# A change to a kernel

A Trainium2 kernel in raw Bass. Each change is traced through the code before it is run; then its result is given, and at the end why.

## The inputs

From the reference program:

~~~python
D_MODEL = 1024
BATCH = 1
SEQ = 256
DEPTH = 2
CHUNK = 64
GDN_HEADS = 4
GDN_DK = 128
GDN_DV = 128
CONV_K = 4
GDN_QK = GDN_HEADS * GDN_DK
GDN_V = GDN_HEADS * GDN_DV
CONV_CH = 2 * GDN_QK + GDN_V
SWA_Q_HEADS = 8
SWA_KV_HEADS = 2
SWA_HEAD_DIM = 64
SWA_Q = SWA_Q_HEADS * SWA_HEAD_DIM
SWA_KV = SWA_KV_HEADS * SWA_HEAD_DIM
WINDOW = 128
WINDOW_CHUNKS = WINDOW // CHUNK
ROT_DIM = SWA_HEAD_DIM // 4
ROPE_THETA = 500000.0
D_FF = 3584
N_EXPERTS = 8
TOP_K = 2
EPS = 1e-6
IN_SPLITS = (GDN_QK, GDN_QK, GDN_V, GDN_V, GDN_HEADS, GDN_HEADS,
             SWA_Q, SWA_KV, SWA_KV, D_MODEL, D_MODEL)
IN_WIDTH = sum(IN_SPLITS)
kernel_name = "hybrid_gdn_swa_moe_block"
~~~

The reference program's inputs, by name, type and shape:

~~~text
x: float32 [1, 256, 1024]
c: float32 [1, 1024]
positions: int32 [1, 256]
ada_w: float32 [2, 1024, 6144]
ada_b: float32 [2, 6144]
norm_mix_w: float32 [2, 1024]
norm_ffn_w: float32 [2, 1024]
w_in: float32 [2, 1024, 4872]
conv_w: float32 [2, 4, 1536]
a_log: float32 [2, 4]
dt_bias: float32 [2, 4]
gdn_norm_w: float32 [2, 128]
sinks: float32 [2, 8]
w_a_out: float32 [2, 512, 1024]
w_b_out: float32 [2, 512, 1024]
w_mix_out: float32 [2, 1024, 1024]
ffn_w_gate: float32 [1, 1024, 3584]
ffn_w_up: float32 [1, 1024, 3584]
ffn_w_down: float32 [1, 3584, 1024]
router_w: float32 [1, 1024, 8]
router_b: float32 [1, 8]
moe_w_gate: float32 [1, 8, 1024, 3584]
moe_w_up: float32 [1, 8, 1024, 3584]
moe_w_down: float32 [1, 8, 3584, 1024]
final_norm_w: float32 [1024]
~~~

## The kernel

This version passes the check below. Parts that the changes do not touch are left out, as marked.

~~~python
import math
from contextlib import ExitStack
import numpy as np
import concourse.bass as bass
from concourse import mybir
F32 = mybir.dt.float32
F32R = mybir.dt.float32r
BF16 = mybir.dt.bfloat16
I32 = mybir.dt.int32
ALU = mybir.AluOpType
ACT = mybir.ActivationFunctionType
AX = mybir.AxisListType
P = 128
# ... lines 14 to 17 left out
def build_program(nc, x, c, positions, ada_w, ada_b, norm_mix_w, norm_ffn_w, w_in, conv_w, a_log,
# ... lines 19 to 21 left out
    T = x.shape[1]
    L = ada_w.shape[0]
    KO = D // P
    TB = T // P
    NCH = T // CHUNK
    H = a_log.shape[1]
# ... lines 28 to 44 left out
    RING = 6
    UW = 2048
# ... lines 47 to 95 left out
    u_of = {k: n for n, (k, _) in enumerate(units)}
    split_keys = [k for k, pe_ in units if pe_]
    s_of = {k: n for n, k in enumerate(split_keys)}
    U0, S0 = len(units), len(split_keys)
    MU = 6 * FC
    NS_MIX, NS_FFN, NS_MOE = 2, 3, 3
    buf_of, free_at, last_in, n_ffn = [], [], {}, 0
    for s, k in enumerate(split_keys):
        if k[0] in ("fg", "fu", "fd"):
            if n_ffn == 0:
                last_in[2] = split_keys.index(("wa", 0, 1))
            b, n_ffn = (2 - n_ffn) % NS_FFN, n_ffn + 1
        elif k == ("mix", L - 1, 1, 1):
            b, last_in[2] = 2, split_keys.index(("wa", L - 1, 1))
        else:
            b = s % NS_MIX
        buf_of.append(b)
        free_at.append(last_in[b] + 1 if b in last_in else None)
        last_in[b] = s
    assert not ada1 and U0 % RING == 0 and MU % RING == 0 and S0 % NS_MOE == 0 and MU % NS_MOE == 0
# ... lines 116 to 127 left out
    def unit_dram(key):
        kind, l = key[0], key[1]
        if kind == "ada":
            q, kh = key[2:]
            return k_rows(ada_w[l, kh * 512:(kh + 1) * 512, q * 512:(q + 1) * 512]), 4
        if kind == "qkvz":
            return k_rows(w_in[l, :, key[2] * 256:(key[2] + 1) * 256]), 8
        if kind == "swq":
            return k_rows(w_in[l, key[2] * 512:(key[2] + 1) * 512, C_SWA:C_SWA + 512]), 4
        if kind == "swkv":
            return k_rows(w_in[l, :, C_SWA + 512:C_SWA + 768]), 8
        if kind == "gate":
            return k_rows(w_in[l, :, C_GATE + key[2] * 256:C_GATE + (key[2] + 1) * 256]), 8
        if kind == "wa":
            return k_rows(w_a_out[l, :, key[2] * 512:(key[2] + 1) * 512]), 4
        if kind == "mix":
            cc, kh = key[2:]
# ... lines 145 to 151 left out
    with ctx:
        def sb(name, shape, dt=F32, where=ctx):
            return where.enter_context(nc.sbuf_tensor(name, shape, dt))
        def sem(name):
            return ctx.enter_context(nc.semaphore(name))
        ps = [ctx.enter_context(nc.psum_tensor(f"bank{b}", [P, 512], F32)) for b in range(8)]
# ... lines 158 to 165 stand in the diff
        ident = sb("ident", [P, P])
        ones = sb("ones", [P, P])
        incl_blk = sb("incl_blk", [P, P])
# ... lines 169 to 177 left out
        adac = sb("adac", [P, L, 48])
# ... lines 179 to 181 left out
        w_ba = sb("w_ba", [P, L, KO, 2 * H])
        w_router = sb("w_router", [P, KO, E])
        head_rows = sb("head_rows", [P, 3 * L * H])
        sink_rows = sb("sink_rows", [P, L, NQH])
# ... lines 186 to 188 left out
        ba = sb("ba", [P, TB, 8])
        gb = sb("gb", [P, 6, TB, H])
# ... lines 191 to 201 left out
        def wk(at, *shape):
            n = int(np.prod(shape))
            v = work[:, at:at + n]
            if len(shape) == 2:
                return v.rearrange("p (a b) -> p a b", a=shape[0])
            if len(shape) == 3:
                return v.rearrange("p (a b c) -> p a b c", a=shape[0], b=shape[1])
# ... lines 209 to 215 stand in the diff
        ang = wk(14860, 6, TB * 2 * HALF)
        invf = wk(15060, 2 * HALF)
        qkv = wk(0, 16, T)
# ... lines 219 to 238 left out
        X = wk(8192, TB * H, P)
        XT = wk(9216, TB * H, P)
# ... lines 241 to 253 left out
        w_hi.append(sb("w_hi2", [P, UW], F32R))
        w_lo.append(sb("w_lo2", [P, UW], F32R))
# ... lines 256 to 301 left out
        landed = [sem(f"landed{i}") for i in range(RING)]
        taken = sem("taken")
        hi_ready = sem("hi_ready")
        split_used = sem("split_used")
        x_in = sem("x_in")
        setup_in = sem("setup_in")
        setup_b = sem("setup_b")
# ... lines 309 to 319 left out
        setup_c = sem("late_params_in")
        ada_ps = sem("ada_cols_in_psum")
        ada_s = sem("ada_cols_ready")
        ssq = sem("square_sums")
        rstd_s = sem("rstd_ready")
        xn_s = sem("xn_ready")
        xnT = sem("xn_turned")
# ... lines 327 to 335 stand in the diff
        qkv_s = sem("qkvz_ready")
        sq_s = sem("qk_squares")
        l2_ps = sem("l2_in_psum")
        rinv_s = sem("rinv_ready")
        qkn_s = sem("qk_normed")
        beta_e = sem("beta_exp")
        beta_a = sem("beta_args")
# ... lines 343 to 373 left out
        sw_s = sem("swa_copied")
# ... lines 375 to 451 left out
        SETUP_B = 16 * (4 + TB)
        SETUP_C = 16 * 3
        landed_at, level = [], [0] * RING
        for u, (key, _) in enumerate(units):
# ... lines 456 to 470 left out
        def _(sp):
# ... lines 472 to 483 left out
            sp.dma_start(prm_b[L * 48 + KO:L * 48 + KO + L, :], gdn_norm_w).then_inc(setup_in, 16)
            def load(u):
                key = units[u][0]
                if u >= RING:
                    sp.wait_ge(taken, u - RING + 1)
# ... lines 489 to 491 left out
                if key[0] == "wb":
                    dst = ring[:, u % RING, :].rearrange("p (k n) -> p k n", k=4)
                    for g in range(G):
# ... lines 495 to 498 left out
                        ins.then_inc(landed[u % RING], 16)
                else:
                    src, k = unit_dram(key)
                    dst = ring[:, u % RING, :].rearrange("p (k n) -> p k n", k=k)
                    sp.dma_start(dst, src).then_inc(landed[u % RING], 16)
# ... lines 504 to 507 left out
            for u in range(RING, U0):
                load(u)
                if units[u][0] == ("qkvz", 0, 2):
                    for tb in range(TB):
                        sp.dma_start(pos_i[:, tb:tb + 1],
                                     positions[0, tb * P:(tb + 1) * P].unsqueeze(1)).then_inc(setup_b, 16)
                    sp.dma_start(w_ba[:, 0],
                                 k_rows(w_in[0, :, C_BA:C_BA + 8])).then_inc(setup_b, 16)
                    sp.dma_start(head_rows[:, 0:L * H],
                                 a_log.rearrange("l h -> (l h)").partition_broadcast(P)).then_inc(setup_b, 16)
                    sp.dma_start(head_rows[:, L * H:2 * L * H],
                                 dt_bias.rearrange("l h -> (l h)").partition_broadcast(P)).then_inc(setup_b, 16)
                    sp.dma_start(sink_rows[:].rearrange("p l h -> p (l h)"),
                                 sinks.rearrange("l h -> (l h)").partition_broadcast(P)).then_inc(setup_b, 16)
                if units[u][0] == ("fg", 2):
                    sp.dma_start(w_ba[:, 1],
                                 k_rows(w_in[1, :, C_BA:C_BA + 8])).then_inc(setup_c, 16)
                    sp.dma_start(w_router[:],
                                 k_rows(router_w[0])).then_inc(setup_c, 16)
                    sp.dma_start(rb_row[:], router_b[0].partition_broadcast(P)).then_inc(setup_c, 16)
            def expert_loads(item, e):
                for n, (kind, fc, half) in enumerate(moe_units):
                    sp.wait_ge(taken, U0 + n - RING + 1 + item * MU)
# ... lines 531 to 554 left out
        def _(pool):
            n_chain = [0]
            def link(ins):
                n_chain[0] += 1
                ins.then_inc(pool_c, 1)
                pool.wait_ge(pool_c, n_chain[0])
# ... lines 561 to 610 left out
            for l in range(L):
# ... lines 612 to 619 left out
                pool.tensor_tensor(x1, pr[0], pr[1], ALU.subtract)
                pool.tensor_tensor(x2, pr[2], pr[3], ALU.add).then_inc(rot_s, 1)
            pool.wait_ge(mix_s, 4 * L)
# ... lines 623 to 654 left out
        def _(act):
            n_chain = [0]
            def link(ins):
                n_chain[0] += 1
# ... lines 659 to 675 stand in the diff
                act.wait_ge(split_used, s_of[key] + 1)
            def norm(m, tmp, ready):
                act.activation(stat[:, 15:16], one_c[:], ACT.Sqrt)
# ... lines 679 to 685 left out
            def h_high(m, tmp):
                for kp in range(4):
                    act.wait_ge(hmod, 4 * m + kp + 1)
                    act.copy(hT_hi[:, 2 * kp:2 * kp + 2, :], tmp[:, 2 * kp:2 * kp + 2, :]).then_inc(h_hi_s, 1)
            act.wait_ge(cols_s, 1)
            act.activation(c_silu[:], cols[:, COL_C:COL_C + KO], ACT.Silu).then_inc(csil, 1)
            for l in range(L):
                norm(2 * l, f_tmp if l else m_tmp, [(xf_s, tb + 1) if l else (x_in, 16) for tb in range(TB)])
                if l == 0:
                    ahead(("qkvz", 0, 0), 0)
                h_high(2 * l, m_tmp)
# ... lines 697 to 705 left out
                for j in range(6):
                    ahead(("qkvz", l, j))
                    if j == 0:
                        act.activation(stat[:, 15:16], one_c[:], ACT.Silu)
                    product(("qkvz", l, j))
                    if j >= 2:
                        act.wait_ge(conv_s, 6 * l + j - 1)
                    act.copy(raw[j % 2][:, :, PAD:], ps[j % 2][:].rearrange("p (a b) -> p a b", a=2)).then_inc(raw_s, 1)
# ... lines 714 to 719 left out
                ahead(("swq", l, 1), 0)
                silu_of(5)
                product(("swq", l, 1))
                for tb in range(TB):
                    act.copy(a_qk[:, tb, 0:NQH, :].rearrange("p (j g) d -> p g j d", g=G),
                             ps[2 + tb][:].rearrange("p (g j d) -> p g j d", g=G, j=J)).then_inc(sw_s, 1)
                product(("swkv", l), 1)
                for tb in range(TB):
                    act.copy(a_qk[:, tb, NQH:NQH + G, :],
                             ps[tb][:, 0:P].rearrange("p (g d) -> p g d", g=G)).then_inc(sw_s, 1)
                    act.copy(a_v[:, tb, :], ps[tb][:, P:2 * P]).then_inc(sw_s, 1)
                ahead(("qkvz", l, 7), 0)
                act.preload_act_table_set("natural_log_exp_and_others")
                for j in range(4):
                    act.wait_ge(l2_ps, 4 * l + j + 1)
                    act.activation(rinv[:, 2 * j:2 * j + 2, :].rearrange("p a b -> p (a b)"), ps[4 + j][:],
                                   ACT.Ln, bias=eps_c[:, 0:1]).then_inc(ln_s, 1)
                act.wait_ge(ln_s, 4 * (l + 1))
                act.activation(rinv, rinv, ACT.Exp, scale=-0.5).then_inc(rinv_s, 1)
                act.wait_ge(beta_a, l + 1)
                act.activation(gb[:, 0], ba[:, :, 0:H], ACT.Exp, scale=-1.0)
                link(act.activation(gb[:, 4], gb[:, 3], ACT.Exp, scale=-1.0))
                if l == 0:
                    act.activation(head_rows[:, 2 * L * H:3 * L * H], head_rows[:, 0:L * H], ACT.Exp)
                act.activation(gb[:, 4], gb[:, 4], ACT.Ln, bias=one_c[:, 0:1]).then_inc(beta_e, 1)
                for j in (6, 7):
                    product(("qkvz", l, j), 0)
# ... lines 747 to 750 left out
                for t in (0, 1):
                    att(t)
                    act.copy(a_qT[:, 2 * t:2 * t + 2, :].rearrange("p a b -> p (a b)"),
                             ps[t % 4][:]).then_inc(att_a, 1)
                att(2)
                act.copy(a_kT, ps[2][:, 0:T]).then_inc(att_a, 1)
# ... lines 757 to 763 left out
                def turned_p(tb):
                    for n in range(2 * (tb + 1)):
                        t = T_TURN[tb] + n
                        att(t)
                        act.copy(a_pt[:, 4 * n:4 * n + 4, :].rearrange("p a b -> p (a b)"),
                                 ps[t % 4][:]).then_inc(att_a, 1)
                def out_high(tb):
                    for g in range(G):
# ... lines 772 to 774 left out
                        act.copy(ob_hi[rows, :, tb * P:(tb + 1) * P],
# ... lines 776 to 800 left out
                for n in range(4):
                    act.wait_ge(tok_ps, 4 * l + n + 1)
                    dst = (v_tok, k_tok)[n // 2][:, n % 2]
                    act.copy(dst.rearrange("p h d -> p (h d)"), ps[(6, 7, 4, 5)[n]][:]).then_inc(tok_s, 1)
                ahead(("gate", l, 7), 0)
                for n in range(NCH):
                    rows = slice((n % 2) * CHUNK, (n % 2 + 1) * CHUNK)
                    act.wait_ge(vn_ps, NCH * l + n + 1)
                    act.copy(v_new[rows].rearrange("p h d -> p (h d)"), ps[5][rows, :]).then_inc(vn_s, 1)
# ... lines 810 to 817 left out
                act.wait_ge(split_used, s_of[("gate", l, 7)] + 1)
# ... lines 819 to 830 left out
                act.copy(oa_hi[:], OT).then_inc(oa_h, 1)
                ahead(("wa", l, 1), 0)
                for cc in range(2):
                    ahead(("mix", l, cc, 0), 0)
                    act.wait_ge(y_sum_s, 2 * l + cc + 1)
                    act.copy(hT_hi[:, 4 * cc:4 * cc + 4, :], y_sum[:, 4 * cc:4 * cc + 4, :]).then_inc(y_hi_s, 1)
                ahead(("mix", l, 1, 1), 1)
                if l == 0:
# ... lines 839 to 846 left out
                    def f_high(i):
                        if i >= 2:
                            act.wait_ge(split_used, s_of[("fd", i - 2)] + 1)
                        act.wait_ge(fh_s, i + 1)
                        act.copy(f_hi[i % 2][:], f_h[:]).then_inc(fhh_s, 1)
# ... lines 852 to 862 left out
            def split(i, p):
                act.wait_ge(landed[p % RING],
                            16 * (MU // RING) * i + (level[p % RING] + 16 * (p // RING + 1)))
                act.wait_ge(split_used, MU * i + (S0 + p - NS_MOE + 1))
                act.copy(w_hi[MOE_BUF[p % NS_MOE]][:], ring[:, p % RING, :]).then_inc(hi_ready, 1)
            act.activation(stat[:, 15:16], one_c[:], ACT.Sqrt)
            split(0, 0)
            for tb in range(TB):
                act.wait_ge(mix_s, 4 * L - 3 + tb)
# ... lines 872 to 880 left out
            act.copy(e_tmp[:, 4:8, 0:P], ps[1][:].rearrange("p (k t) -> p k t", k=4)).then_inc(rawa_s, 1)
            for tb in range(TB):
                act.wait_ge(mix_s, 4 * L - 1 + tb)
# ... lines 884 to 894 left out
            act.copy(e_gt[:, 512:1024], ps[7][:]).then_inc(gt_s, 1)
            act.copy(stat[:, 9:10], one_c[:]).then_inc(ms_s, 1)
# ... lines 897 to 899 left out
            act.copy(xg_hi[:, 0:4, :], e_xf[:, 0:4, :]).then_inc(xgh0_s, 1)
            act.wait_ge(ga_s, 2)
            act.copy(xg_hi[:, 4:8, :], e_xf[:, 4:8, :]).then_inc(xgh_s, 1)
            def copy_y(i):
                act.wait_ge(yr_out, 16 * i + 16)
                act.wait_ge(split_used, S0 + MU * i)
                for n in range(2):
                    act.copy(e_y[:, n * 512:(n + 1) * 512], ps[6 + n][:]).then_inc(y_c, 1)
            def item(i, first=False, last=False):
                if not first:
                    copy_y(i)
                for p, (kind, fc, half) in enumerate(moe_units):
                    if p + 2 < MU or not last:
                        split(i, p + 2)
                    if kind == "g" and half == 1:
                        act.wait_ge(split_used, MU * i + (S0 + p + 1))
# ... lines 916 to 918 left out
                    if f is not None:
                        act.wait_ge(mt_ps, FC * i + (f + 2))
                        act.wait_ge(split_used, MU * i + (S0 + (mp[("d", f - 2, 1)] + 1 if f >= 2 else 0)))
                        act.copy(h_hi[f % 2][:].rearrange("p a b -> p (a b)"), ps[4][:]).then_inc(mhh_s, 1)
                    if (kind, fc, half) == ("d", FC - 2, 1) and not last:
                        act.wait_ge(ga_s, 2 * i + 4)
                        act.wait_ge(split_used, MU * i + (S0 + mp[("u", FC - 1, 1)] + 1))
                        act.copy(xg_hi[:], e_xf[:]).then_inc(xgh_s, 1)
# ... lines 927 to 944 left out
        def _(pe):
            def by_token(o, xh, xl, wh, wl, start, stop):
                pe.matmul(o, xh, wh, start=start, stop=False)
                pe.matmul(o, xh, wl, start=False, stop=False)
                return pe.matmul(o, xl, wh, start=False, stop=stop)
# ... lines 950 to 953 left out
            def parts(key, k):
                pe.wait_ge(taken, u_of[key] + 1)
                b = buf_of[s_of[key]]
                return (w_hi[b][:].rearrange("p (k n) -> p k n", k=k),
                        w_lo[b][:].rearrange("p (k n) -> p k n", k=k))
            def ada_piece(l, q, bank, begun=False):
                pe.wait_ge(taken, u_of[("ada", l, q, 1)] + 1)
# ... lines 961 to 965 left out
            def fed_rows(q, kh):
                u = u_of[("ada", 0, q, kh)]
                pe.wait_ge(landed[u % RING], landed_at[u])
# ... lines 969 to 976 left out
            def tokens(tb):
                return slice(tb * P, (tb + 1) * P)
# ... lines 979 to 982 left out
            def turn_raw(n):
                cc, tb = divmod(n, TB)
                pe.wait_ge(mix_s, 4 * L - 3 + n)
# ... lines 986 to 989 left out
            def turn_x(m, xn):
                pe.wait_ge(xn_s, 2 * m + 2)
                for kp in range(4):
                    for k in range(2):
                        for tb in range(TB):
                            ins = pe.transpose(ps[4 + kp][:, k * T + tb * P:k * T + (tb + 1) * P],
                                               xn[:, tb, (2 * kp + k) * P:(2 * kp + k + 1) * P], ident[:])
                    ins.then_inc(xnT, 1)
            def one_block(key, bank, t, m=None):
                wh, wl = parts(key, KO)
                for ko in range(KO):
                    if m is not None and t == 0 and ko % 2 == 0:
                        pe.wait_ge(h_s, 4 * m + ko // 2 + 1)
                    ins = by_channel(ps[bank][:, t * T:(t + 1) * T], wh[:, ko, t * P:(t + 1) * P],
                                     wl[:, ko, t * P:(t + 1) * P], hT_hi[:, ko, :], hT_lo[:, ko, :],
                                     ko == 0, ko == KO - 1)
                if t == 1:
                    ins.then_inc(split_used, 1)
            def two_blocks(key, bank, m=None):
                for t in range(2):
                    one_block(key, bank, t, m)
            def rising_blocks(key, bank, m):
                wh, wl = parts(key, KO)
                for ko in range(KO):
                    if ko % 2 == 0:
                        pe.wait_ge(h_s, 4 * m + ko // 2 + 1)
                    for t in range(2):
                        o = ps[bank][:, t * T:(t + 1) * T]
                        a, b = wh[:, ko, t * P:(t + 1) * P], wl[:, ko, t * P:(t + 1) * P]
                        pe.matmul(o, a, hT_hi[:, ko, :], start=ko == 0 and t == 0, stop=False, skip_group_check=True)
                        pe.matmul(o, a, hT_lo[:, ko, :], start=False, stop=False, skip_group_check=True)
                        ins = pe.matmul(o, b, hT_hi[:, ko, :], start=False, stop=ko == KO - 1, skip_group_check=True)
                ins.then_inc(split_used, 1)
# ... lines 1023 to 1030 left out
            pe.transpose(ps[0][:, 0:P], prm_a, ident[:])
            pe.transpose(ps[0][:, P:2 * P], prm_b, ident[:]).then_inc(prm_t, 1)
            for l in range(L):
# ... lines 1034 to 1042 left out
                else:
                    warm(4, 1)
                    pe.wait_ge(fold_s, 1)
                    for ko in range(KO):
                        ins = pe.matmul(ps[3][:, 0:E], ones[:], w_rs[:, ko, :], start=ko == 0, stop=ko == KO - 1)
# ... lines 1048 to 1059 stand in the diff
                if l == 0:
                    pe.wait_ge(ada_s, 1)
                for j in range(6):
                    if j >= 2:
                        pe.wait_ge(raw_s, 6 * l + j - 1)
                    if j:
# ... lines 1066 to 1082 stand in the diff
                        for kk in range(4):
                            ko = 4 * kh + kk
                            ins = by_token(ps[2 + tb][:], hT_hi[:, ko, tokens(tb)], hT_lo[:, ko, tokens(tb)],
                                           wh[:, kk, :], wl[:, kk, :], ko == 0, ko == KO - 1)
# ... lines 1087 to 1096 stand in the diff
                for j in (6, 7):
                    two_blocks(("qkvz", l, j), j - 4)
                def step(t):
                    if t >= 4:
                        att_freed(pe, l, t - 4)
# ... lines 1102 to 1107 stand in the diff
                        for tb in range(TB):
                            j = 2 * t + jj
                            ins = pe.transpose(b[:, jj * T + tb * P:jj * T + (tb + 1) * P],
                                               a_qk[:, tb, 2 * j:2 * j + 2, :].rearrange("p g d -> p (g d)"), ident[:])
# ... lines 1112 to 1114 left out
                for tb in range(TB):
                    ins = pe.transpose(b[:, tb * P:(tb + 1) * P],
                                       a_qk[:, tb, NQH:NQH + G, :].rearrange("p g d -> p (g d)"), ident[:])
                ins.then_inc(att_ps, 1)
                pe.wait_ge(att_a, NATT_A * l + 3)
                def scores(tb):
                    keys, per = P * (tb + 1), 4 // (tb + 1)
                    for n in range(NQH // per):
                        t = T_SCORE[tb] + n
                        b = step(t)
                        for m in range(per):
# ... lines 1126 to 1128 left out
                            ins = pe.matmul(b[:, m * keys:(m + 1) * keys], a_qT[rows, j, tokens(tb)],
                                            a_kT[rows, 0:keys], start=True, stop=True)
                        ins.then_inc(att_ps, 1)
                def turn_p(tb):
                    pe.wait_ge(pn_s, TB * l + tb + 1)
                    for n in range(2 * (tb + 1)):
                        b = step(T_TURN[tb] + n)
                        for m in range(4):
                            h, kb = divmod(4 * n + m, tb + 1)
                            ins = pe.transpose(b[:, m * P:(m + 1) * P], a_s[tb][:, h, tokens(kb)], ident[:])
# ... lines 1139 to 1235 left out
                def half_branch(name, cc, banks, xh, xl, half):
                    wh, wl = parts((name, l, cc), 4)
# ... lines 1238 to 1242 left out
                    if half == 1:
                        ins.then_inc(split_used, 1)
# ... lines 1245 to 1247 left out
                def gate_piece(i):
                    late, piece = divmod(i, 6)
                    t, third = divmod(piece, 3)
                    wh, wl = parts(("gate", l, 6 + late), KO)
# ... lines 1252 to 1257 left out
                    if piece == 5:
                        ins.then_inc(split_used, 1)
# ... lines 1260 to 1325 left out
                for kh in range(2):
                    pe.wait_ge(y_s, 2 * l + kh + 1)
                    for cc in range(2):
                        wh, wl = parts(("mix", l, cc, kh), 4)
# ... lines 1330 to 1339 left out
                        ins.then_inc(split_used, 1)
                        if kh == 0 and cc == 1:
                            gate_row(2 * l + 1, m_dg, (3, 1))
                if l == 0:
                    warm(20, 5)
                    turn_x(1, f_xn)
                    def f_down(i):
                        wh, wl = parts(("fd", i), 2)
# ... lines 1348 to 1357 left out
                        ins.then_inc(split_used, 1)
# ... lines 1359 to 1427 left out
            def item(i, first=False, last=False):
                for p, (kind, fc, half) in enumerate(moe_units):
                    b = MOE_BUF[p % NS_MOE]
                    pe.wait_ge(taken, MU * i + (U0 + p + 1))
                    if kind in "gu":
# ... lines 1433 to 1441 left out
                        wh, wl = (w[b][:].rearrange("p (k n) -> p k n", k=4) for w in (w_hi, w_lo))
                        bank = ps[2 * (fc % 2) + (kind == "u")]
# ... lines 1444 to 1447 left out
                    else:
# ... lines 1449 to 1454 left out
                        wh, wl = (w[b][:].rearrange("p (k n) -> p k n", k=2) for w in (w_hi, w_lo))
# ... lines 1456 to 1464 left out
                    ins.then_inc(split_used, 1)
# ... lines 1466 to 1475 left out
                    if p == mp[("g", 3 if first else 2, 0)]:
                        if last:
                            pe.wait_ge(pw_s, 1)
                            pe.wait_ge(ga_s, 2 * i + 2)
                            for tb in range(TB):
                                ins = pe.transpose(ps[5][:, tb * P:(tb + 1) * P], e_pw[:, tb, :], ident[:])
# ... lines 1482 to 1502 left out
            for k in range(4):
                hf, tb = divmod(k, 2)
                pe.wait_ge(yw_s, hf + 1)
                pe.matmul(ps[k][:], e_pwT[:, tokens(tb)], e_y[:, hf * 512:(hf + 1) * 512],
                          start=True, stop=True).then_inc(cb_ps, 1)
        @block.vector
        def _(dve):
# ... lines 1510 to 1514 left out
            def link(ins):
                dve.wait_ge(dve_c, mark(ins))
            def f32(t):
                return t.bitcast(F32)
            def wide(ap, shape, axis):
                return ap.unsqueeze(axis).to_broadcast(shape)
            done = [0]
            def take(u):
                key = units[u][0]
# ... lines 1524 to 1529 stand in the diff
                l, q, kh = key[1:]
                n = NQ * l + q
                acc = ada_acc[:, n % 2, :]
                dve.wait_ge(landed[u % RING], landed_at[u])
                if kh == 0 and n >= 2:
                    dve.wait_ge(ada_ps, n - 1)
                if kh == 1:
                    dve.wait_ge(taken, u_of[("ada", l, q, 0)] + 1)
                w = ring[:, u % RING, :].rearrange("p (k n) -> p k n", k=4)
                mine = 4 - FED if n < NQA else 4
                for kk in range(mine):
# ... lines 1541 to 1547 left out
                    else:
                        ins.then_inc(taken, 1)
# ... lines 1550 to 1553 left out
            def ahead(key, by=1):
                take_upto(u_of[split_keys[min(s_of[key] + by, S0 - 1)]])
            def product(key, by=1):
                ahead(key, by)
                dve.wait_ge(split_used, s_of[key] + 1)
# ... lines 1559 to 1564 left out
            def fold_router():
                dve.wait_ge(setup_c, SETUP_C)
                at_w = COL_NF + (L - 1) * KO
                link(dve.scalar_tensor_tensor(wsc3[:], adac[:, L - 1, 4 * KO:5 * KO], 1.0,
                                              cols[:, at_w:at_w + KO], ALU.add, ALU.mult))
                dve.tensor_tensor(w_rt[:], w_router[:], wide(wsc3[:], [P, KO, E], 2), ALU.mult)
                dve.tensor_tensor(w_rs[:], w_router[:], wide(adac[:, L - 1, 3 * KO:4 * KO], [P, KO, E], 2),
                                  ALU.mult).then_inc(fold_s, 1)
            def modulate(m, tmp, parts=True):
# ... lines 1574 to 1577 left out
                def low(kp):
                    dve.wait_ge(h_hi_s, 4 * m + kp + 1)
                    two = slice(2 * kp, 2 * kp + 2)
                    dve.tensor_tensor(hT_lo[:, two, :], tmp[:, two, :], f32(hT_hi[:, two, :]),
                                      ALU.subtract).then_inc(h_s, 1)
# ... lines 1583 to 1594 left out
            def gate_diag(n, l, v, dg):
                dve.tensor_tensor(dg, wide(ident[:], [P, KO, P], 1),
                                  wide(adac[:, l, v * KO:(v + 1) * KO], [P, KO, P], 2), ALU.mult).then_inc(gtd_s, 1)
# ... lines 1598 to 1606 left out
            def rotary_angles():
                dve.wait_ge(setup_b, SETUP_B)
# ... lines 1609 to 1629 left out
            def ada_columns(l, bank, q0, q1):
                dve.wait_ge(ada_ps, NQ * l + q1)
                dve.tensor_tensor(adac[:, l, 4 * q0:4 * q1], ps[bank][:, 4 * q0:4 * q1],
# ... lines 1633 to 1635 left out
            def low(i, p):
                dve.wait_ge(hi_ready, MU * i + (S0 + p + 1))
                b = MOE_BUF[p % NS_MOE]
                dve.tensor_tensor(w_lo[b][:], ring[:, p % RING, :], f32(w_hi[b][:]), ALU.subtract).then_inc(taken, 1)
            take_upto(u_of[("ada", 0, 1, 0)])
            norm(0, m_xn)
            take_upto(u_of[("ada", 0, NQA - 1, 1)])
            for l in range(L):
                if l == 0:
                    ahead(("qkvz", 0, 0), 0)
# ... lines 1646 to 1649 left out
                modulate(2 * l, m_tmp)
                if l == L - 1:
                    dve.wait_ge(bias_ps, 1)
                    dve.tensor_tensor(rb2[:], rb_row[:], ps[3][:, 0:E], ALU.add)
                ahead(("qkvz", l, 0), 1)
                dve.memset(raw[0][:, :, 0:PAD], 0.0)
# ... lines 1656 to 1674 stand in the diff
                    at = [0, 0]
                    for tap in range(CTAPS):
                        for t in range(2):
                            cc = COL_CONV + l * CTAPS * 12 + tap * 12 + 2 * j + t
# ... lines 1679 to 1682 left out
                                dve.wait_ge(dve_c, at[t])
                                ins = dve.scalar_tensor_tensor(cv[j % 2][:, t, :], src, cols[:, cc:cc + 1],
                                                               cv[j % 2][:, t, :], ALU.mult, ALU.add)
                            if tap == CTAPS - 1 and t == 1:
# ... lines 1687 to 1692 stand in the diff
                dve.tensor_tensor(kT, kT, rinv[:, 4:8, :], ALU.mult).then_inc(qkn_s, 1)
                dve.wait_ge(beta_e, l + 1)
                link(dve.tensor_scalar(gb[:, 0], gb[:, 0], 1.0, None, ALU.add))
                dve.reciprocal(gb[:, 1], gb[:, 0])
                link(dve.scalar_tensor_tensor(gb[:, 2], gb[:, 2], 0.0, gb[:, 4], ALU.max, ALU.add))
                link(dve.scalar_tensor_tensor(gb[:, 5], gb[:, 2], -1.0,
                                              wide(head_rows[:, (2 * L + l) * H:(2 * L + l + 1) * H], [P, TB, H], 1),
# ... lines 1700 to 1702 left out
                for rows, mask, src in ((g_rows[0], ident, 1), (g_rows[1], after_blk, 5), (g_rows[2], incl_blk, 5)):
                    for tb in range(TB):
                        ins = dve.tensor_tensor(rows[:, tb, :].rearrange("p (h c) -> p h c", h=H),
                                                wide(mask[:], [P, H, P], 1),
                                                wide(gb[:, src, tb, :], [P, H, P], 2), ALU.mult)
                ins.then_inc(grow_s, 1)
                def evacuate(tb):
                    keys, per = P * (tb + 1), 4 // (tb + 1)
                    am, sm = (am0, am1)[tb], smax[:, tb]
                    for n in range(NQH // per):
                        t = T_SCORE[tb] + n
                        dve.wait_ge(att_ps, NTASK * l + t + 1)
                        dve.scalar_tensor_tensor(a_s[tb][:, n * per:(n + 1) * per, :],
                                                 ps[t % 4][:].rearrange("p (h k) -> p h k", h=per), float(DH) ** -0.5,
                                                 wide(am[:], [P, per, keys], 1), ALU.mult, ALU.add).then_inc(att_d, 1)
# ... lines 1718 to 1720 left out
                    dve.tensor_tensor(sm[:, 3, :], sink_rows[:, l, :], sm[:, 1, :], ALU.subtract)
                    dve.tensor_scalar(sm[:, 0, :], sm[:, 1, :], -1.0, None, ALU.mult).then_inc(mx_s, 1)
                def divide(tb):
# ... lines 1724 to 1727 left out
                    dve.tensor_tensor(a_s[tb], a_s[tb], wide(sm[:, 2, :], [P, NQH, P * (tb + 1)], 2),
                                      ALU.mult).then_inc(pn_s, 1)
                def out_low(tb):
                    for g in range(G):
                        rows = slice(g * DH, (g + 1) * DH)
                        dve.wait_ge(obh_s, 4 * l + 2 * tb + g + 1)
                        dve.tensor_tensor(ob_lo[rows, :, tb * P:(tb + 1) * P],
                                          ps[(T_PV[tb] + g) % 4][rows, :].rearrange("p (j q) -> p j q", j=J),
                                          f32(ob_hi[rows, :, tb * P:(tb + 1) * P]), ALU.subtract).then_inc(att_d, 1)
# ... lines 1737 to 1769 left out
                dve.tensor_tensor(X, eye, U, ALU.subtract).then_inc(inv0, 1)
                ahead(("gate", l, 1), 0)
                for lev in range(1, 6):
                    for tb in range(TB):
# ... lines 1774 to 1777 left out
                        dve.tensor_tensor(U[:, heads, :], ps[4 + tb][:].rearrange("p (h c) -> p h c", h=H),
                                          wide(lev_mask[:, lev, :], [P, H, P], 1), ALU.mult).then_inc(u_s, 1)
# ... lines 1780 to 1787 left out
                    for tb in range(TB):
                        heads = slice(tb * H, (tb + 1) * H)
                        dve.wait_ge(xu_ps, 10 * l + 2 * (lev - 1) + tb + 1)
                        to, bank = (X, 6 + tb) if lev < 5 else (XT, 2 + tb)
                        dve.tensor_tensor(to[:, heads, :], to[:, heads, :],
                                          ps[bank][:].rearrange("p (h c) -> p h c", h=H),
                                          ALU.subtract).then_inc(xx_s, 1)
                ahead(("gate", l, 7), 0)
                for n in range(NCH):
                    tb, par = divmod(n, 2)
                    rows = slice(par * CHUNK, (par + 1) * CHUNK)
                    if n:
                        dve.wait_ge(ks_ps, 3 * l + n)
                        dve.tensor_tensor(resid[rows].rearrange("p h d -> p (h d)"),
                                          v_tok[rows, tb].rearrange("p h d -> p (h d)"), ps[4][rows, :],
                                          ALU.subtract).then_inc(res_s, 1)
# ... lines 1804 to 1831 left out
                dve.tensor_tensor(oa_lo[:], OT, f32(oa_hi[:]), ALU.subtract).then_inc(oa_s, 1)
# ... lines 1833 to 1835 left out
                for cc in range(2):
# ... lines 1837 to 1844 left out
                    dve.tensor_tensor(hT_lo[:, half, :], y_sum[:, half, :], f32(hT_hi[:, half, :]),
                                      ALU.subtract).then_inc(y_s, 1)
# ... lines 1847 to 1873 left out
                if l == 0:
                    norm(1, f_xn)
                    modulate(1, f_tmp)
                    for i in range(2 * FC):
# ... lines 1878 to 1885 left out
                        dve.tensor_tensor(f_lo[i % 2][:], f_h[:], f32(f_hi[i % 2][:]), ALU.subtract).then_inc(fhl_s, 1)
# ... lines 1887 to 1936 left out
            dve.tensor_tensor(lg[:, 8, :, 0:1], top2, top1, ALU.subtract).then_inc(lg_s, 1)
# ... lines 1938 to 1976 left out
            def slot_indices(n, bank):
                dve.wait_ge(ix_ps, n)
                dve.tensor_copy(rows_f[:, 4:8], ps[bank][:, 0:4]).then_inc(rowc_s, 1)
# ... lines 1980 to 2034 left out
            dve.tensor_tensor(xg_lo[:, 0:4, :], e_xf[:, 0:4, :], f32(xg_hi[:, 0:4, :]), ALU.subtract).then_inc(xg0_s, 1)
            gathered(1, 2, 3)
            dve.wait_ge(xgh_s, 1)
            dve.tensor_tensor(xg_lo[:, 4:8, :], e_xf[:, 4:8, :], f32(xg_hi[:, 4:8, :]), ALU.subtract).then_inc(xg_s, 1)
            def item(i, first=False, last=False):
                for p, (kind, fc, half) in enumerate(moe_units):
# ... lines 2041 to 2065 left out
                    if kind == "u" and half == 1:
                        dve.wait_ge(ms_s, FC * i + (fc + 2))
                        dve.wait_ge(split_used, MU * i + (S0 + p + 1))
# ... lines 2069 to 2072 left out
                    if f is not None:
                        dve.wait_ge(mhh_s, FC * i + (f + 1))
                        dve.tensor_tensor(h_lo[f % 2][:].rearrange("p a b -> p (a b)"), ps[4][:],
                                          f32(h_hi[f % 2][:]).rearrange("p a b -> p (a b)"),
                                          ALU.subtract).then_inc(mhl_s, 1)
# ... lines 2078 to 2093 left out
                    if at == ("d", FC - 2, 1) and not last:
                        dve.wait_ge(xgh_s, i + 2)
                        dve.tensor_tensor(xg_lo[:], e_xf[:], f32(xg_hi[:]), ALU.subtract).then_inc(xg_s, 1)
# ... lines 2097 to 2109 left out
            for hf in range(2):
                cs = slice(hf * 512, (hf + 1) * 512)
                if hf:
                    dve.wait_ge(split_used, MU * end + (S0 + MU))
# ... lines 2114 to 2151 left out
~~~

## The check

Each version is built for the chip and then run in the instruction-level simulator with its race detector on. The run must end, and the outputs must be finite and agree with the reference within bounds. A version can fail by a data race, a semaphore race, a deadlock, NaN or inf, wrong values, a read of memory that it has not written, or a refusal by the build. The simulator fills memory that was never written with NaN and refuses most reads of bytes that still belong to an earlier tile. The race detector takes semaphore waits and drains, with what follows from them, as order. Queue order serves between TensorE's matmuls and transposes, except in the row-tile case below; on another engine it does not order a compute instruction's write after an earlier compute instruction's read, whatever the distance. It also counts as data races, when nothing orders them, two engines on one PSUM bank and 32-partition quadrant, reads included; two matmuls from different row tiles of one tiling mode into one bank and quadrant; and two Pool instructions in which different Q7 cores both read or both write the same 16 partitions, the cores being counted from each operand's start partition. A wait on an engine's compute instruction covers its earlier compute instructions. Most reads of SBUF or PSUM bytes last written under another tensor's name are refused, padding included.

## Change 1, to the kernel above

~~~diff
--- before.py
+++ after.py
@@ -158,8 +158,10 @@
         h_rows = nc.dram_tensor("h_rows", (T, D), F32, kind="Internal").ap()
         y_rows = nc.dram_tensor("y_rows", (2 * T + P, D), F32, kind="Internal").ap()
         ring = sb("ring", [P, RING, UW])
-        w_hi = [sb(f"w_hi{i}", [P, UW], F32R) for i in range(NS_MIX)]
-        w_lo = [sb(f"w_lo{i}", [P, UW], F32R) for i in range(NS_MIX)]
+        wide_hi = [sb(f"w_hi{i}", [P, UW + KO * 2 * H], F32R) for i in range(NS_MIX)]
+        wide_lo = [sb(f"w_lo{i}", [P, UW + KO * 2 * H], F32R) for i in range(NS_MIX)]
+        w_hi = [t[:, 0:UW] for t in wide_hi]
+        w_lo = [t[:, 0:UW] for t in wide_lo]
         xs = sb("xs", [P, TB, D])
         hT_hi = sb("hT_hi", [P, KO, T], F32R)
         hT_lo = sb("hT_lo", [P, KO, T], F32R)
@@ -209,7 +211,6 @@
             return v
         m_xn = wk(0, TB, D)
         m_tmp = wk(8192, KO, T)
-        ba_rows = wk(10240, T)
         prm_a = wk(14400, P)
         prm_b = wk(14528, P)
         pos_i = wk(14848, 2 * TB)[:, 0:TB].bitcast(I32)
@@ -327,9 +328,6 @@
         hmod = sem("h_modulated")
         h_hi_s = sem("h_hi_ready")
         h_s = sem("h_ready")
-        bar_ps = sem("ba_rows_in_psum")
-        bar_s = sem("ba_rows_ready")
-        ba_ps = sem("ba_in_psum")
         ba_s = sem("ba_copied")
         raw_s = sem("raw_ready")
         conv_s = sem("conv_done")
@@ -659,17 +657,25 @@
                 ins.then_inc(act_c, 1)
                 act.wait_ge(act_c, n_chain[0])
             done = [0]
-            def hi(u_wait, ring_slot, buf, free):
+            def hi(u_wait, ring_slot, buf, free, ba_of=None):
                 act.wait_ge(landed[ring_slot], u_wait)
                 if free is not None:
                     act.wait_ge(split_used, free)
-                act.copy(w_hi[buf][:], ring[:, ring_slot, :]).then_inc(hi_ready, 1)
+                if ba_of is None:
+                    act.copy(w_hi[buf][:], ring[:, ring_slot, :]).then_inc(hi_ready, 1)
+                else:
+                    both = wide_hi[buf][:].rearrange("p (k n) -> p k n", k=KO)
+                    act.wait_ge(setup_c if ba_of else setup_b, SETUP_C if ba_of else SETUP_B)
+                    act.copy(both[:, :, 2 * P:2 * P + 2 * H], w_ba[:, ba_of])
+                    act.copy(both[:, :, 0:2 * P],
+                             ring[:, ring_slot, :].rearrange("p (k n) -> p k n", k=KO)).then_inc(hi_ready, 1)
             def ahead(key, by=1):
                 upto = min(s_of[key] + by, S0 - 1)
                 while done[0] <= upto:
                     s = done[0]
                     u = u_of[split_keys[s]]
-                    hi(landed_at[u], u % RING, buf_of[s], free_at[s])
+                    hi(landed_at[u], u % RING, buf_of[s], free_at[s],
+                       split_keys[s][1] if split_keys[s][0] == "swkv" else None)
                     done[0] += 1
             def product(key, by=1):
                 ahead(key, by)
@@ -1048,12 +1054,6 @@
                     ins.then_inc(bias_ps, 1)
                     warm(16, 1)
                     turn_x(2 * l, m_xn)
-                def narrow(w, bank):
-                    pe.wait_ge(setup_c if l else setup_b, SETUP_C if l else SETUP_B)
-                    for ko in range(KO):
-                        ins = pe.matmul(ps[bank][0:2 * H, 0:T], w[:, ko, :], m_tmp[:, ko, :],
-                                        start=ko == 0, stop=ko == KO - 1)
-                    ins.then_inc(bar_ps, 1)
                 def l2(j):
                     pe.wait_ge(sq_s, 4 * l + j + 1)
                     pe.matmul(ps[4 + j][:], ones[:], sq[j % 2], start=True, stop=True).then_inc(l2_ps, 1)
@@ -1066,17 +1066,8 @@
                         two_blocks(("qkvz", l, j), j % 2)
                     else:
                         rising_blocks(("qkvz", l, 0), 0, 2 * l)
-                    if j == 0:
-                        narrow(w_ba[:, l], 2)
-                    if j == 1:
-                        pe.wait_ge(bar_s, l + 1)
-                        for tb in range(TB):
-                            ins = pe.transpose(ps[2][:, 8 * tb:8 * tb + 8], ba_rows[0:2 * H, tokens(tb)],
-                                               ident[0:2 * H, 0:2 * H])
-                        ins.then_inc(ba_ps, 1)
                     if j >= 3:
                         l2(j - 3)
-                pe.wait_ge(ba_s, l + 1)
                 for kh in range(2):
                     wh, wl = parts(("swq", l, kh), 4)
                     for tb in range(TB):
@@ -1087,10 +1078,12 @@
                     ins.then_inc(split_used, 1)
                 l2(3)
                 pe.wait_ge(raw_s, 6 * (l + 1))
-                wh, wl = parts(("swkv", l), KO)
+                pe.wait_ge(taken, u_of[("swkv", l)] + 1)
+                wh, wl = (w[buf_of[s_of[("swkv", l)]]][:].rearrange("p (k n) -> p k n", k=KO)
+                          for w in (wide_hi, wide_lo))
                 for tb in range(TB):
                     for ko in range(KO):
-                        ins = by_token(ps[tb][:, 0:2 * P], hT_hi[:, ko, tokens(tb)], hT_lo[:, ko, tokens(tb)],
+                        ins = by_token(ps[tb][:, 0:2 * P + 2 * H], hT_hi[:, ko, tokens(tb)], hT_lo[:, ko, tokens(tb)],
                                        wh[:, ko, :], wl[:, ko, :], ko == 0, ko == KO - 1)
                 ins.then_inc(split_used, 1)
                 pe.wait_ge(sw_s, 6 * l + 2)
@@ -1102,6 +1095,7 @@
                     return ps[t % 4]
                 pe.wait_ge(rot_s, l + 1)
                 pe.wait_ge(sw_s, 6 * (l + 1))
+                pe.wait_ge(ba_s, l + 1)
                 for t in (0, 1):
                     b = step(t)
                     for jj in range(2):
@@ -1524,6 +1518,13 @@
                 if key[0] != "ada":
                     s = s_of[key]
                     dve.wait_ge(hi_ready, s + 1)
+                    if key[0] == "swkv":
+                        high, low = (w[buf_of[s]][:].rearrange("p (k n) -> p k n", k=KO) for w in (wide_hi, wide_lo))
+                        dve.tensor_tensor(low[:, :, 2 * P:2 * P + 2 * H], w_ba[:, key[1]],
+                                          f32(high[:, :, 2 * P:2 * P + 2 * H]), ALU.subtract)
+                        dve.tensor_tensor(low[:, :, 0:2 * P], ring[:, u % RING, :].rearrange("p (k n) -> p k n", k=KO),
+                                          f32(high[:, :, 0:2 * P]), ALU.subtract).then_inc(taken, 1)
+                        return
                     dve.tensor_tensor(w_lo[buf_of[s]][:], ring[:, u % RING, :], f32(w_hi[buf_of[s]][:]),
                                       ALU.subtract).then_inc(taken, 1)
                     return
@@ -1656,19 +1657,8 @@
                 link(dve.memset(raw[1][:, :, 0:PAD], 0.0))
                 for j in range(6):
                     ahead(("qkvz", l, j), 1)
-                    if j == 0:
-                        dve.wait_ge(bar_ps, l + 1)
-                        dve.tensor_copy(ba_rows[0:2 * H, :], ps[2][0:2 * H, 0:T]).then_inc(bar_s, 1)
                     if l == 0 and j == 1:
                         rotary_angles()
-                    if j == 2:
-                        dve.wait_ge(ba_ps, l + 1)
-                        dve.tensor_copy(ba[:].rearrange("p t n -> p (t n)"), ps[2][:, 0:16]).then_inc(ba_s, 1)
-                        dve.wait_ge(ba_s, l + 1)
-                        link(dve.tensor_tensor(gb[:, 2], ba[:, :, H:2 * H],
-                                               wide(head_rows[:, (L + l) * H:(L + l + 1) * H], [P, TB, H], 1), ALU.add))
-                        dve.scalar_tensor_tensor(gb[:, 3], gb[:, 2], -1.0, gb[:, 2], ALU.mult,
-                                                 ALU.max).then_inc(beta_a, 1)
                     dve.wait_ge(raw_s, 6 * l + j + 1)
                     if j >= 2:
                         dve.wait_ge(qkv_s, 8 * l + j - 1)
@@ -1687,6 +1677,15 @@
                                 ins.then_inc(conv_s, 1)
                             else:
                                 at[t] = mark(ins)
+                ahead(("qkvz", l, 6), 0)
+                dve.wait_ge(split_used, s_of[("swkv", l)] + 1)
+                for tb in range(TB):
+                    ins = dve.tensor_copy(ba[:, tb, :], ps[tb][:, 2 * P:2 * P + 2 * H])
+                ins.then_inc(ba_s, 1)
+                dve.wait_ge(ba_s, l + 1)
+                link(dve.tensor_tensor(gb[:, 2], ba[:, :, H:2 * H],
+                                       wide(head_rows[:, (L + l) * H:(L + l + 1) * H], [P, TB, H], 1), ALU.add))
+                dve.scalar_tensor_tensor(gb[:, 3], gb[:, 2], -1.0, gb[:, 2], ALU.mult, ALU.max).then_inc(beta_a, 1)
                 ahead(("qkvz", l, 7), 0)
                 dve.wait_ge(rinv_s, l + 1)
                 dve.scalar_tensor_tensor(qT, qT, float(DK) ** -0.5, rinv[:, 0:4, :], ALU.mult, ALU.mult)
~~~

### Trace

1. The diff hunk by hunk.
 - Allocation: `wide_hi`/`wide_lo`, [P, 2048+64], replace the first two `w_hi`/`w_lo`; `w_hi`, `w_lo` become slices 0:2048.
 - `ba_rows` (work 10240, T columns) and the semaphores `bar_ps`, `bar_s`, `ba_ps` go.
 - ScalarE `hi` gains `ba_of`: for swkv it copies `w_ba[:, l]` into columns 256:264 of each 264-wide row, then the ring unit into 0:256. `ahead` passes the layer.
 - TensorE: `narrow`, the small transposes and the wait on `ba_s` before swq go; the swkv matmul widens to 264 columns of `ps[0]`, `ps[1]`; a `ba_s` wait appears before the attention steps.
 - VectorE `take`: two subtracts for swkv.
 - VectorE: the `ba_rows` and `ba` copies leave the conv loop; after it come a wait on swkv's `split_used`, copies of `ps[tb][:, 256:264]` into `ba`, then `gb[:, 2]`, `gb[:, 3]` and `beta_a`.

2. Shapes and space. KO = 1024/128 = 8 and H = 4, so KO·2·H = 64 and the row is 2112 = 8 × 264. The view "p (k n)" with k=8 has n = 2P + 2H = 264, and all columns are covered by the two copies. Growth is 4 buffers × 256 B = 1 KiB per partition; no total can be formed from the printed lines. The PSUM output is 264 fp32 = 1056 B, inside a 2 KiB bank. `ps[2]` in the old code held `ba`; it is now free for swq.

3. Who writes the new operands before their first read? `w_ba[:, 0]` comes with `setup_b`, `w_ba[:, 1]` with `setup_c`. ScalarE waits for SETUP_B or SETUP_C before its copy. VectorE's subtract reads `w_ba` and high after `hi_ready >= s+1`; that increment sits on the second ScalarE copy, and a wait on an engine's compute instruction covers its earlier compute instructions; ScalarE had passed its own wait on SETUP_B or SETUP_C before that copy, so the DMA's arrival follows too. `taken` sits on the second VectorE subtract and covers the first for TensorE. Closed.

4. Can the tail columns be overwritten while read? Ordinary units use columns 0:2048 of the same tensor; swkv's view also spans 0:2112. Reuse goes by `free_at`: `hi` waits on `split_used` before the first write into the buffer, and VectorE follows `hi_ready`. Closed for both halves.

5. Does the moved `ba_s` wait deadlock? VectorE finishes conv j=5, then `ahead(("qkvz", l, 6), 0)`. The printed TensorE order is qkvz 0..5, swq 0, swq 1, swkv, qkvz 6, 7. `split_used` is incremented once per product and waited on as `s_of[key] + 1`, so the split order is the same and qkvz 6 is swkv's successor. For l=0, with qkvz 0 at s=0, swq 1 is s=7, swkv s=8, qkvz 6 s=9. VectorE's take of s=9 waits for `hi_ready >= 10`; ScalarE supplies that in `product(("swkv", l), 1)`, whose `ahead` reaches s=9, needing `free_at` = swq 1's product (`split_used >= 8`). TensorE swq 1 needs only `taken` of earlier units. TensorE swkv waits `raw_s` 6 and `sq_s` 4, which do not wait for `ba`, as far as printed. Then VectorE waits `split_used >= 9` and `ba_s` is reached. ScalarE's `beta_a` wait comes after its swkv copies. No cycle shows.

6. Who reads `ps[0]` and `ps[1]` after swkv? ScalarE:
 `product(("swkv", l), 1)`
 `act.copy(a_qk[:, tb, NQH:NQH + G, :]..., ps[tb][:, 0:P]...)`
 `act.copy(a_v[:, tb, :], ps[tb][:, P:2 * P]).then_inc(sw_s, 1)`
 and VectorE:
 `dve.wait_ge(split_used, s_of[("swkv", l)] + 1)`
 `ins = dve.tensor_copy(ba[:, tb, :], ps[tb][:, 2 * P:2 * P + 2 * H])`.
 Both engines are released by the same value, `split_used >= 9` at l=0. tb=0: ScalarE reads bank 0 columns 0:128 and 128:256 on all 128 partitions; VectorE reads bank 0 columns 256:264 on all 128 partitions. tb=1: the same on bank 1. The columns differ, but bank and quadrants are the same. By the Trainium skill's PSUM page, two engines on one bank and quadrant collide, ScalarE read against VectorE read at disjoint columns included, and the hardware does not arbitrate.

7. Is there an order from elsewhere? Question one: does VectorE's `hi_ready` wait cover the ScalarE copies? The last one it waits for is s=9, issued inside `product(("swkv", l), 1)` by `ahead`, before the copies. The next ScalarE `hi` after the copies is qkvz 7 (s=10), in `ahead(("qkvz", l, 7), 0)`; VectorE takes that only after its own `ba` copies and `beta_a`. Question two: does VectorE wait on `sw_s`? Not in the printed stretch from the conv loop to the copies, which is whole. Question three: does ScalarE wait on `ba_s` between the product and its copies? Those lines are printed without a gap; its first later wait tied to `ba` is `beta_a`, after the copies. Neither direction is ordered.

8. The other uses of those banks. The TensorE attention steps, which reuse banks 0..3, wait on `sw_s` 6(l+1) and now on `ba_s`, so TensorE writes follow both readers. qkvz 6 and 7 write banks 2 and 3 after `sw_s >= 6l+2`. These close. The `gb` chain waits on `ba_s` before reading `ba`, and `head_rows` follows the `setup_b` wait of `rotary_angles`.

9. Values. b and a were formed from fp32 `m_tmp` with `w_ba`; now they come from the hi/lo split of both through three products, the precision of the swkv columns. Column order H, 2H is kept. No wrong value appears here.

10. Weighing. The one fault is that ScalarE and VectorE read banks 0 and 1 after the same `split_used` value with nothing between them, in each layer. It does not depend on a hidden line, since the unit order follows from the printed TensorE sequence and the `split_used` counts. The forecast is a data race reported as a PSUM bank conflict at layer 0's swkv evacuation.

Verdict before the run: it fails with a data race (chance of passing: 4 in 100).

### Result

The version failed with a data race.

~~~text
PsumBankConflict: PSUM bank conflict (core 0): Activation READ(bank0) and the earlier DVE READ(bank0) both use PSUM bank 0, partitions 0-31, and nothing orders them: the earlier instruction is DVE instruction #128 and engine Activation is only synchronized with DVE instructions through #122.
Prior Instruction I-10681 : DVE TensorCopy wait:S[split_used]>=9 out=[dt.float32@ba_set:[[16, 128], [1, 8]]] in=[dt.float32@bank0_set+256:[[512, 128], [1, 8]]] 
Current Instruction I-1295 : ACT TensorCopy wait:S[split_used]>=9 out=[dt.float32@work_set+8704:[[17152, 128], [1, 128]]] in=[dt.float32@bank0_set:[[512, 128], [1, 128]]]  update:S[swa_copied]++1
~~~

## Trying a fix

Steps 6 and 7 found it: the ScalarE read of bank0 (I-1295) and the VectorE read at +256 (I-10681) both wait only for `split_used` >= 9. VectorE #128 lies past #122, the last ScalarE knows. A repair can order the pair; VectorE can wait on `sw_s`.

~~~diff
--- before.py
+++ after.py
@@ -1680,4 +1680,5 @@
                 ahead(("qkvz", l, 6), 0)
                 dve.wait_ge(split_used, s_of[("swkv", l)] + 1)
+                dve.wait_ge(sw_s, 6 * (l + 1))
                 for tb in range(TB):
                     ins = dve.tensor_copy(ba[:, tb, :], ps[tb][:, 2 * P:2 * P + 2 * H])
~~~

ScalarE raises `sw_s` twice after swq and four times after swkv, so 6 * (l + 1) follows its last read of `ps[0]` and `ps[1]` in either layer. Its wait on `beta_a` stands after those copies, so no cycle forms, and TensorE waits on both `sw_s` and `ba_s` before the attention steps. The remaining risk is an order that `bar_ps` or the old `ba_s` wait supplied to left-out lines, or a difference in values. Chance of passing: 85 in 100.

The patched version passed the check.

The run confirms that `sw_s` orders the two readers and that the added wait brings no deadlock or wrong value in the simulator; the patched version was not run on a chip. It cures the fault and keeps the whole change. The bank 0 copy waits for more than it has to: `6 * l + 4` covers ScalarE's reads of that bank, so its overlap with ScalarE's bank 1 copies is given up.

## Why change 1 failed

The check's text and the Trainium skill's PSUM page give the rule: two engines on one bank and quadrant conflict, reads included and columns irrelevant. By that page, colliding readers on a chip raise the error and mostly get wrong data. Before the change `ba` lay in `ps[2]`, read by VectorE, and TensorE's `pe.wait_ge(ba_s, l + 1)` kept swq, and so ScalarE's copies of its result, behind that read.

The trace in hindsight. The forecast was right. Step 6 decided it, and step 7 shut off the ways in which an order could have come. Step 5's absence of a deadlock rested partly on left-out producers of `sq_s`; the failing run reached the conflict, and the patched version ran to its end with the widened product and the late `ba_s` wait, so the doubt is settled. The same holds for step 9's values. Bank 1 and layer 1 have the same pair of unordered reads by the printed lines, but the failing run reported nothing past bank 0; the patched version's wait covers them too.

To carry over. When results are packed into spare columns of a PSUM bank that another engine already evacuates in the same quadrant, check that one engine does all the reading or that something, such as a wait, orders the two readers; disjoint columns and a shared producer semaphore do not order them.
